# A change to a kernel

A Trainium2 kernel in raw Bass. Each change is traced through the code before it is run; then its result is given, and at the end why.

## The inputs

From the reference program:

~~~python
D_MODEL = 1024
BATCH = 1
SEQ = 256
DEPTH = 2
GRID_W = 64
CTX_LEN = 256
N_MIXERS = 2
DIFF_HEAD_DIM = 64
DIFF_HEADS = D_MODEL // (2 * DIFF_HEAD_DIM)
GQA_HEAD_DIM = 128
GQA_Q_HEADS = D_MODEL // GQA_HEAD_DIM
GQA_KV_HEADS = 2
GQA_GROUP = GQA_Q_HEADS // GQA_KV_HEADS
Q_BLOCK = 128
ROPE_THETA = 10000.0
N_GROUPS = 4
EXPERTS_PER_GROUP = 8
N_EXPERTS = N_GROUPS * EXPERTS_PER_GROUP
EXPERT_TOP_K = 2
EXPERT_HIDDEN = D_MODEL // 4
N_MOD = 6
LN_EPS = 1e-5
RMS_EPS = 1e-6
DEEPNORM_ALPHA = (2 * DEPTH) ** 0.25
DEEPNORM_BETA = (8 * DEPTH) ** -0.25
N_DIFF_LAYERS = (DEPTH + 1) // 2
N_GQA_LAYERS = DEPTH // 2
kernel_name = "hybrid_diffattn_gqa_hmoe_prefix_dit"
~~~

The reference program's inputs, by name, type and shape:

~~~text
x: float32 [1, 256, 1024]
c: float32 [1, 1024]
ctx: float32 [1, 256, 1024]
c_ctx: float32 [1024]
w_mod: float32 [2, 1024, 6144]
b_mod: float32 [2, 6144]
ln_mix_g: float32 [2, 1024]
ln_mix_b: float32 [2, 1024]
ln_ffn_g: float32 [2, 1024]
ln_ffn_b: float32 [2, 1024]
diff_w_qkv: float32 [1, 1024, 3072]
diff_w_o: float32 [1, 1024, 1024]
diff_lambda_q1: float32 [1, 64]
diff_lambda_k1: float32 [1, 64]
diff_lambda_q2: float32 [1, 64]
diff_lambda_k2: float32 [1, 64]
diff_subln_g: float32 [1, 128]
gqa_w_qkv: float32 [1, 1024, 1536]
gqa_w_o: float32 [1, 1024, 1024]
gqa_q_norm_g: float32 [1, 128]
gqa_k_norm_g: float32 [1, 128]
moe_w_group: float32 [2, 1024, 4]
moe_b_group: float32 [2, 4]
moe_w_router: float32 [2, 1024, 32]
moe_b_router: float32 [2, 32]
moe_w_gate: float32 [2, 4, 8, 1024, 256]
moe_w_up: float32 [2, 4, 8, 1024, 256]
moe_w_down: float32 [2, 4, 8, 256, 1024]
~~~

## The kernel

This version passes the check below. Parts that the changes do not touch are left out, as marked.

~~~python
from contextlib import ExitStack
import math
import numpy as np
import concourse.bass as bass
from concourse import mybir
F32 = mybir.dt.float32
I32 = mybir.dt.int32
BF16 = mybir.dt.bfloat16
ALU = mybir.AluOpType
ACT = mybir.ActivationFunctionType
AX = mybir.AxisListType.X
P = 128
D = 1024
KT = D // P
SEQ, CTX = 256, 256
DEPTH = 2
GRID_W = 64
TILES = (SEQ + CTX) // P
CTX_TILES = CTX // P
N_MOD = 6
DIFF_D = 64
GQA_D = 128
GQA_HEADS, GQA_KV = 8, 2
N_GROUPS, PER_GROUP = 4, 8
N_EXP = N_GROUPS * PER_GROUP
HID = D // 4
LN_EPS, RMS_EPS = 1e-5, 1e-6
ALPHA = (2 * DEPTH) ** 0.25
ROPE_THETA = 10000.0
CHUNK = 64
FAR = 65536
# ... lines 32 to 37 stand in the diff
C_ALL = C_MISC + 8
def constants():
    c = np.zeros((P, C_ALL), np.float32)
    c[:, C_ID:C_ID + P] = np.eye(P)
    c[:, C_TRI:C_TRI + P] = np.arange(P)[:, None] < np.arange(P)[None, :]
    for base, d in ((C_ROPE0, DIFF_D), (C_ROPE1, GQA_D)):
        n = np.arange(SEQ)
        axis_dim = d // 2
        inv = np.float32(ROPE_THETA) ** (-np.arange(0, axis_dim, 2, dtype=np.float32) / np.float32(axis_dim))
        pos = np.stack([n // GRID_W, n % GRID_W], -1).astype(np.float32)
        ang = pos[:, :, None] * inv.astype(np.float32)
        cos, sin = np.cos(ang), np.sin(ang)
        full_cos = np.stack([cos, cos], 2).reshape(SEQ, d)
        full_sin = np.stack([-sin, sin], 2).reshape(SEQ, d)
        for t in range(2):
            c[:, base + t * d:base + (t + 1) * d] = full_cos[t * P:(t + 1) * P]
# ... lines 54 to 56 left out
    c[:, C_MISC] = p
    c[:, C_MISC + 1] = FAR + p // CHUNK
    c[:, C_MISC + 2] = 4 * p
    for t in range(4):
        c[:, C_MISC + 4 + t] = 512 * t - FAR
    return c
def bc(ap, axis, n):
    shape = list(ap.shape)
    shape.insert(axis, n)
    return ap.unsqueeze(axis).broadcast_to(shape)
class Chain:
    def __init__(self, eng, sem, count):
        self.eng, self.sem, self.count = eng, sem, count
# ... lines 70 to 73 left out
class WeightStream:
# ... lines 75 to 78 left out
    def add(self, src):
        self.items.append(src)
        return len(self.items) - 1
    def load_until(self, sp, ring, last):
        while self.loaded < min(last, len(self.items)):
# ... lines 84 to 94 left out
    def level(self, n):
        return 16 * (self.first[n % UNITS] + n // UNITS + 1)
    def seal(self):
        self.first = list(self.fills)
def build(nc, a, consts, iota, out):
# ... lines 100 to 102 left out
    def lasting_sem(name):
        return ctx.enter_context(nc.semaphore(name))
    phase_sems = ExitStack()
    of_phases = []
    def sem(name):
        of_phases.append(phase_sems.enter_context(nc.semaphore(name)))
        return of_phases[-1]
# ... lines 110 to 120 left out
    cst = sb("cst", [P, C_ALL])
    cT = sb("cT", [P, KT, 2])
    small = sb("small", [P, 64])
    region = sb("region", [P, 19 * 1024])
    PS = ctx.enter_context(nc.psum_tensor("PS", [P, 8, 512], F32))
    ident = cst[:, C_ID:C_ID + P]
    tri = cst[:, C_TRI:C_TRI + P]
    table = sb("table", [1, 128], I32)
    y_dram = nc.dram_tensor("expert_rows", (4 * P * TILES, 512), F32, kind="Internal").ap()
    arrived = [lasting_sem(f"unit_arrived{i}") for i in range(UNITS)]
    unit_used = lasting_sem("unit_used")
    chain_sem = {e: lasting_sem(f"chain_{e}") for e in ("dve", "act", "pool")}
# ... lines 133 to 138 left out
    def reg(off, shape, dt=F32):
        n = int(np.prod(shape))
        v = region[:, off:off + (n if dt != BF16 else n // 2)]
        if dt != F32:
            v = v.bitcast(dt)
        if len(shape) == 1:
            return v
        names = "abcd"[:len(shape)]
        return v.rearrange(f"p ({' '.join(names)}) -> p {' '.join(names)}", **{m: s for m, s in zip(names, shape)})
    def mod_row(comp, cond, half):
        return 32 * (2 * (comp % 2) + half) + cond, comp // 2
    def spread_row(pe, bank, layer, row, third):
        sel = ident[:, row:row + 1].broadcast_to([P, P])
        return pe.matmul(PS[:, bank, :], sel, mods[:, layer, third, :], start=True, stop=True)
    def mod_units(ws, layer, third):
        return [ws.add(a["w_mod"][layer, k * P:(k + 1) * P, third * UNIT:(third + 1) * UNIT]) for k in range(KT)]
    def col_units(ws, w, c0):
        v = w.rearrange("(k p) c -> p k c", p=P)
        return [ws.add(v[:, 4 * h:4 * h + 4, c0:c0 + 512]) for h in range(2)]
# ... lines 158 to 162 left out
    def mod_third(pe, ws, units):
        for k, n in enumerate(units):
            pe.wait_ge(ws.arrived[n % UNITS], ws.level(n))
            for j in range(4):
                mm = pe.matmul(PS[32 * j:32 * j + 2, 7, :], cT[:, k, :], unit(ws, n)[:, 512 * j:512 * j + 512],
                               start=(k == 0), stop=(k == KT - 1))
# ... lines 169 to 184 left out
    s_rows = lasting_sem("norm_rows_in")
# ... lines 186 to 189 left out
    def copy_mods(act, layer, third):
        for j in range(4):
            ins = act.activation(mods[32 * j:32 * j + 2, layer, third, :], PS[32 * j:32 * j + 2, 7, :], ACT.Copy)
        return ins
    crow = reg(0, [P])
    with nc.Block() as block:
        @block.sync
        def _(sp):
            sp.dma_start(cst[:, :], consts).then_inc(s_in, 16)
# ... lines 199 to 216 left out
        def _(pe):
            pe.wait_ge(s_in, 80)
            pe.transpose(PS[:, 0, 0:16], crow[0:16, :], ident[0:16, 0:16]).then_inc(s_ct, 1)
# ... lines 220 to 222 left out
        def _(act):
            act.wait_ge(s_ct, 1)
            act.activation(cT[:, :, :].rearrange("p k c -> p c k"),
                           PS[:, 0, 0:16].rearrange("p (c k) -> p c k", c=2), ACT.Silu).then_inc(s_cs, 1)
            act.wait_ge(unit_used, KT)
# ... lines 228 to 230 left out
    def add_bias(layer, thirds, tag):
        s_b = sem(f"bias_in{tag}")
        brow = reg(0, [3, 512])
        with nc.Block() as block:
# ... lines 235 to 241 left out
            def _(dve):
                dve.wait_ge(s_b, 128)
                for j in range(4):
                    rows = mods[32 * j:32 * j + 2, layer, thirds[0]:thirds[-1] + 1, :]
                    dve.tensor_tensor(rows, rows, brow[32 * j:32 * j + 2, 0:len(thirds), :], ALU.add)
    O_HT = 0
    hT = reg(O_HT, [KT, 512])
    def modulated_columns(layer):
        modT = reg(16 * 1024, [4, P])
        modT1 = reg(16 * 1024 + 512, [4, P])
# ... lines 252 to 255 left out
        with nc.Block() as block:
            @block.tensor
            def _(pe):
                for b in range(4):
                    mm = pe.transpose(PS[:, 0, b * P:(b + 1) * P], mods[:, layer, 0, b * P:(b + 1) * P], ident)
                mm.then_inc(s_mt, 1)
                for k in range(KT):
                    if k >= 4:
                        pe.wait_ge(s_xte, k - 3)
                    for t in range(TILES):
                        mm = pe.transpose(PS[:, 1 + k % 4, t * P:(t + 1) * P], xres[:, t, k * P:(k + 1) * P], ident)
                    mm.then_inc(s_xt, 1)
            @block.vector
            def _(dve):
# ... lines 270 to 272 left out
                link(dve.tensor_scalar(modT1, modT, 1.0, None, ALU.add))
                for k in range(KT):
                    dve.wait_ge(s_xt, k + 1)
                    for cond in range(2):
                        s_col = mod_row(0, cond, k // 4)[0]
                        a_col = mod_row(1, cond, k // 4)[0]
                        ins = dve.tensor_scalar(hT[:, k, cond * 256:cond * 256 + 256],
                                                PS[:, 1 + k % 4, cond * 256:cond * 256 + 256],
                                                modT1[:, k % 4, a_col:a_col + 1], modT[:, k % 4, s_col:s_col + 1],
                                                ALU.mult, ALU.add)
                    ins.then_inc(s_xte, 1)
    qT0 = reg(4096, [4, 2, 512])
    kT0 = reg(8192, [4, 512])
    v0 = reg(10240, [TILES, 512])
    o0 = reg(12288, [TILES, D])
    pbuf = reg(16384, [2, 2, 512])
    aTb = reg(18432, [2, 512])
    def qkv0(hg):
# ... lines 291 to 305 left out
        with nc.Block() as block:
            @block.sync
            def _(sp):
                ws0.load_until(sp, ring, used[0] + 6 + 8 * sum(t is not None for t in third_of) + UNITS)
            @block.tensor
            def _(pe):
                def turn(i):
# ... lines 313 to 315 left out
                    for b in range(4):
                        mm = pe.transpose(PS[:, 4 + i % 2, b * P:(b + 1) * P], tmp[:, i % 2, b * P:(b + 1) * P], ident)
                    mm.then_inc(s_tr, 1)
                n_third = 0
                for i, (c, t) in enumerate(steps):
# ... lines 321 to 326 left out
                    for k in range(KT):
                        mm = pe.matmul(PS[:, i % 4, :], hT[:, k, t * P:(t + 1) * P], unit_cols(ws0, units, k),
                                       start=(k == 0), stop=(k == KT - 1))
# ... lines 330 to 332 left out
                    if t == TILES - 1:
                        pe.transpose(PS[:, 6, 0:P], ident, ident).then_inc(unit_used, 1)
                    if 2 <= i < 10:
                        turn(i - 2)
                    if t == TILES - 1 and third_of[c] is not None:
# ... lines 338 to 343 left out
            def _(act):
                def turn_copy(i):
# ... lines 346 to 348 left out
                    if c == 0:
                        if i == 0:
                            act.wait_ge(s_z, 1)
                        act.activation(qT0[0:64, :, 0, t * P:(t + 1) * P], bank[0:64], ACT.Copy)
                        act.activation(qT0[64:128, :, 1, t * P:(t + 1) * P], bank[64:128], ACT.Copy).then_inc(s_te, 1)
                    else:
                        act.activation(kT0[:, :, t * P:(t + 1) * P], bank, ACT.Copy).then_inc(s_te, 1)
                n_third = 0
                for i, (c, t) in enumerate(steps):
                    if not rotated[i]:
# ... lines 359 to 362 left out
                        act.activation(dst, PS[:, i % 4, :], ACT.Copy).then_inc(s_ae, 1)
                    if 2 <= i < 10:
                        turn_copy(i - 2)
                    if t == TILES - 1 and third_of[c] is not None:
# ... lines 367 to 382 left out
        used[0] += 6 + 8 * sum(t is not None for t in third_of)
    def rotate(dve, link, src, dst, tmp, d, base, t):
        cos = cst[:, base + t * d:base + (t + 1) * d]
        sin = cst[:, base + (2 + t) * d:base + (3 + t) * d]
# ... lines 387 to 393 left out
        for h in range(2):
            link(dve.tensor_tensor(t5[:, :, :, h, :], s5[:, :, :, 1 - h, :], bc(sn[:, :, h, :], 1, n), ALU.mult))
        link(dve.tensor_tensor(d3, s3, bc(cos, 1, n), ALU.mult))
        return dve.tensor_tensor(dst, dst, tmp, ALU.add)
    def attention(tag, iters, maps, q_of, k_of, v_of, keys_of, o_of, scale):
# ... lines 399 to 410 left out
        with nc.Block() as block:
            @block.tensor
            def _(pe):
# ... lines 414 to 421 left out
                def turn(i):
# ... lines 423 to 426 left out
                    for b in range(nk // P):
                        mm = pe.transpose(PS[:, 4 + i % 2, b * P:(b + 1) * P], pbuf[:, i % 2, 0, b * P:(b + 1) * P], ident)
# ... lines 429 to 446 left out
            def _(dve):
                link = dve_chain(dve)
                def maxima(i):
# ... lines 450 to 453 left out
                    link(dve.tensor_reduce(nb[:, i % 2, 0:maps], PS[:, 2 * (i % 2):2 * (i % 2) + maps, 0:nk], AX, ALU.max))
                    dve.tensor_scalar(nb[:, i % 2, 0:maps], nb[:, i % 2, 0:maps], -scale, None, ALU.mult).then_inc(s_nb, 1)
                def norm(i):
# ... lines 457 to 461 left out
                    if maps == 1:
                        dve.tensor_scalar(p0, p0, rs[:, b, 0:1], None, ALU.mult).then_inc(s_pn, 1)
                        return
                    p1 = pbuf[:, b, 1, 0:nk]
                    link(dve.tensor_scalar(p1, p1, rs[:, b, 1:2], small[:, 16:17], ALU.mult, ALU.mult))
                    dve.scalar_tensor_tensor(out=p0, in0=p0, scalar=rs[:, b, 0:1], in1=p1, op0=ALU.mult, op1=ALU.add)\
# ... lines 468 to 474 left out
            def _(act):
# ... lines 476 to 484 left out
                def turn_copy(i):
# ... lines 486 to 489 left out
                    act.activation(aTb[:, i % 2, 0:nk], PS[:, 4 + i % 2, 0:nk], ACT.Copy).then_inc(s_at, 1)
                def o_copy(i):
                    act.wait_ge(s_pv, i + 1)
                    act.activation(o_of(iters[i]), PS[:, 6 + i % 2, 0:P], ACT.Copy).then_inc(s_o, 1)
# ... lines 494 to 500 left out
    def diff_lambda():
# ... lines 502 to 505 left out
        rows = reg(18432, [4, DIFF_D])
        with nc.Block() as block:
# ... lines 508 to 514 left out
            def _(dve):
# ... lines 516 to 518 left out
                link(dve.tensor_tensor(r4[:, :, 0, :], r4[:, :, 0, :], r4[:, :, 1, :], ALU.mult))
                dve.tensor_reduce(small[:, 12:14], r4[:, :, 0, :], AX, ALU.add).then_inc(s_d, 1)
                dve.wait_ge(s_e, 1)
                link(dve.tensor_tensor(small[:, 16:17], small[:, 15:16], small[:, 14:15], ALU.subtract))
                dve.tensor_scalar(small[:, 16:17], small[:, 16:17], -init, None, ALU.add)
                dve.tensor_scalar(small[:, 21:22], small[:, 20:21], 1.0 - init, None, ALU.mult)
# ... lines 525 to 528 left out
    def turn_o(layer, tiles, o, oT):
        s_ss = sem(f"o_squares{layer}")
        s_dn = sem(f"o_scaled{layer}")
# ... lines 532 to 535 left out
        nt = len(tiles)
        ss = small[:, 24:24 + nt * 8].rearrange("p (t h) -> p t h", t=nt)
        junk = pbuf[:, 0, :, :]
        with nc.Block() as block:
# ... lines 540 to 545 left out
            def _(dve):
                link = dve_chain(dve)
                if layer == 0:
                    sqr = junk.rearrange("p a b -> p (a b)")
                    for t in range(nt):
                        link(dve.tensor_tensor(sqr, o[:, t, :], o[:, t, :], ALU.mult))
                        link(dve.tensor_reduce(ss[:, t, :], sqr.rearrange("p (h e) -> p h e", h=8), AX, ALU.add))
                    dve.tensor_scalar(ss, ss, 1.0 / P, RMS_EPS, ALU.mult, ALU.add).then_inc(s_vr, 1)
                    dve.wait_ge(s_sq, 1)
                    link(dve.reciprocal(ss, ss))
                    for t in range(nt):
                        o3 = o[:, t, :].rearrange("p (h e) -> p h e", h=8)
                        dve.tensor_tensor(o3, o3, bc(ss[:, t, :], 2, P), ALU.mult).then_inc(s_dn, 1)
                for t in range(nt):
                    for h in range(2):
# ... lines 561 to 564 left out
                        if layer == 0:
                            dve.tensor_scalar(dst, src, small[:, 21:22], None, ALU.mult).then_inc(s_te, 1)
# ... lines 567 to 569 left out
            def _(pe):
                for t in range(nt):
                    if layer == 0:
                        pe.wait_ge(s_dn, t + 1)
                    for h in range(2):
# ... lines 575 to 577 left out
                        for b in range(4):
                            mm = pe.transpose(PS[:, i % 4, b * P:(b + 1) * P],
                                              o[:, t, (4 * h + b) * P:(4 * h + b + 1) * P], ident)
                        mm.then_inc(s_tr, 1)
    def norm_tile(dve, link, y, t, stat, sem_var, sem_root, n):
        link(dve.tensor_tensor(y, y, PS[:, 0:2, :].rearrange("p a b -> p (a b)"), ALU.mult))
        link(dve.scalar_tensor_tensor(out=y, in0=xres[:, t, :], scalar=ALPHA, in1=y, op0=ALU.mult, op1=ALU.add))
        for h in range(2):
            last = dve.bn_stats(stat[:, 6 * h:6 * h + 6], y[:, 512 * h:512 * h + 512])
        link(last)
        link(dve.bn_aggr(stat[:, 12:14], stat[:, 0:12].rearrange("p (a b) -> p a b", a=2)))
        dve.tensor_scalar(stat[:, 14:15], stat[:, 13:14], LN_EPS, None, ALU.add).then_inc(sem_var, 1)
        dve.wait_ge(sem_root, n)
        link(dve.reciprocal(stat[:, 15:16], stat[:, 14:15]))
        link(dve.tensor_scalar(y, y, stat[:, 12:13], stat[:, 15:16], ALU.subtract, ALU.mult))
        link(dve.tensor_tensor(y, y, PS[:, 2:4, :].rearrange("p a b -> p (a b)"), ALU.mult))
        return dve.tensor_tensor(xres[:, t, :], y, PS[:, 4:6, :].rearrange("p a b -> p (a b)"), ALU.add)
    stat = small[:, 0:16]
    def project_o(layer, tiles, oT, units, ws):
# ... lines 597 to 601 left out
        s_dn = sem(f"ln_done{layer}")
        ybuf = reg(16384, [2, D])
        nt = len(tiles)
        with nc.Block() as block:
# ... lines 606 to 609 left out
            def _(pe):
                for comp_row in range(4):
                    mm = spread_row(pe, 2 + comp_row, layer, 32 * comp_row + 2, 0)
                for i, t in enumerate(tiles):
                    cond = int(t >= CTX_TILES)
                    for h in range(2):
# ... lines 616 to 620 left out
                        for k in range(KT):
                            mm = pe.matmul(PS[:, 6 + h, :], oT[:, k, i * P:(i + 1) * P], unit_cols(ws, units[h], k),
                                           start=(k == 0), stop=(k == KT - 1))
                        mm.then_inc(s_pr, 1)
                    if i == 0 or (t == CTX_TILES):
                        if i > 0:
                            pe.wait_ge(s_dn, i)
# ... lines 628 to 632 left out
            def _(act):
                for i in range(nt):
                    for h in range(2):
                        act.wait_ge(s_pr, 2 * i + h + 1)
                        if i >= 2:
                            act.wait_ge(s_dn, i - 1)
                        act.activation(ybuf[:, i % 2, 512 * h:512 * h + 512], PS[:, 6 + h, :], ACT.Copy).then_inc(s_pe, 1)
# ... lines 640 to 642 left out
            def _(dve):
                link = dve_chain(dve)
                for i, t in enumerate(tiles):
                    dve.wait_ge(s_pe, 2 * i + 2)
                    dve.wait_ge(s_gb, 1 if (layer == 1 or t < CTX_TILES) else 2)
                    norm_tile(dve, link, ybuf[:, i % 2, :], t, stat, s_vr, s_rt, i + 1).then_inc(s_dn, 1)
    h_tok = reg(0, [TILES, D])
    hTm = reg(4096, [KT, 512])
    wrt = reg(8192, [KT, 36])
    rbias = reg(8480, [36])
    XW = 2 * P * TILES + CHUNK
    xs = reg(9792, [KT, XW])
    sel = reg(4096, [TILES, 2 * P * TILES])
    O_L = 18496
    rank_v = reg(O_L, [TILES, N_EXP])
    place = reg(O_L + 128, [TILES, 2])
    gates = reg(O_L + 136, [TILES, 2])
    dest_b = reg(O_L + 144, [TILES, N_EXP], BF16)
# ... lines 661 to 666 stand in the diff
        s_tr = sem(f"ffn_turned{layer}")
        s_te = sem(f"ffn_turn_copied{layer}")
        s_w = sem(f"router_in{layer}")
        nt = len(tiles)
        conds = [0, 1] if layer == 0 else [1]
        with nc.Block() as block:
            @block.sync
            def _(sp):
                wr3 = wrt
                sp.dma_start(wr3[:, :, 0:N_GROUPS], a["moe_w_group"][layer].rearrange("(k p) g -> p k g", p=P)).then_inc(s_w, 16)
                sp.dma_start(wr3[:, :, N_GROUPS:36], a["moe_w_router"][layer].rearrange("(k p) g -> p k g", p=P)).then_inc(s_w, 16)
                sp.dma_start(rbias[:, 0:N_GROUPS], a["moe_b_group"][layer:layer + 1, :].broadcast_to([P, N_GROUPS])).then_inc(s_w, 16)
                sp.dma_start(rbias[:, N_GROUPS:36], a["moe_b_router"][layer:layer + 1, :].broadcast_to([P, N_EXP])).then_inc(s_w, 16)
                sp.wait_ge(s_w, 64)
            @block.tensor
            def _(pe):
# ... lines 683 to 688 left out
                for i in range(nt):
                    for h in range(2):
# ... lines 691 to 697 left out
                        for b in range(4):
                            mm = pe.transpose(PS[:, bank, b * P:(b + 1) * P], h_tok[:, i, (4 * h + b) * P:(4 * h + b + 1) * P], ident)
                        mm.then_inc(s_tr, 1)
            @block.vector
            def _(dve):
                link = dve_chain(dve)
                for i, t in enumerate(tiles):
# ... lines 705 to 708 left out
                    link(dve.scalar_tensor_tensor(out=h_tok[:, i, :], in0=scale_b, scalar=1.0, in1=xres[:, t, :],
                                                  op0=ALU.add, op1=ALU.mult))
                    dve.tensor_tensor(h_tok[:, i, :], h_tok[:, i, :], shift_b, ALU.add).then_inc(s_h, 1)
            @block.scalar
            def _(act):
                for i in range(nt):
                    for h in range(2):
# ... lines 716 to 718 left out
                        act.activation(hTm[:, 4 * h:4 * h + 4, i * P:(i + 1) * P],
                                       PS[:, bank, :].rearrange("p (b c) -> p b c", b=4), ACT.Copy).then_inc(s_te, 1)
    def moe_route(layer, tiles):
        nt = len(tiles)
# ... lines 723 to 732 left out
        def scratch(n, shape=None):
            v = region[:, 9792 + n_small[0]:9792 + n_small[0] + n]
            n_small[0] += n
            if shape is None:
# ... lines 737 to 749 left out
        on = scratch(128)
        off_b = scratch(32)
        col = scratch(8)
        thr = scratch(32)
        M, G = scratch(T_LEN), scratch(T_LEN)
        pad = scratch(T_LEN)
        tabf = scratch(128)
        dtmp = scratch(nt * 32, [nt, 32])
        iota8 = cst[:, C_IOTA:C_IOTA + 8]
        iota = cst[:, C_IOTA:C_IOTA + 512]
        pid = cst[:, C_MISC:C_MISC + 1]
        assert n_small[0] < 8704
        with nc.Block() as block:
            @block.tensor
            def _(pe):
                for t in range(nt):
                    for k in range(KT):
                        mm = pe.matmul(PS[:, 0, t * 36:(t + 1) * 36], hTm[:, k, t * P:(t + 1) * P], wrt[:, k, :],
                                       start=(k == 0), stop=(k == KT - 1))
# ... lines 769 to 782 left out
                pe.matmul(PS[0:1, 5, T_E:T_E + T_LEN], pid[0:32, :], M[0:32, :], start=True, stop=True)
                pe.matmul(PS[0:1, 5, T_OFF:T_OFF + T_LEN], col[0:32, 4:5], M[0:32, :], start=True, stop=True)
                pe.matmul(PS[0:1, 5, T_CB:T_CB + T_LEN], on[0:32, 0:1], G[0:32, :], start=True, stop=True)
                pe.matmul(PS[0:1, 5, T_N:T_N + 1], col[0:32, 1:2], on[0:32, 0:1], start=True, stop=True).then_inc(s_tb, 1)
# ... lines 787 to 791 left out
            def _(dve):
                link = dve_chain(dve)
                tt, ts = dve.tensor_tensor, dve.tensor_scalar
                def first_max(src, n, eq, best, idx, onehot):
                    link(dve.tensor_reduce(best, src, AX, ALU.max))
                    link(tt(eq, src, bc(best, 2, n), ALU.is_lt))
                    link(dve.scalar_tensor_tensor(out=eq, in0=eq, scalar=float(n), in1=bc(iota[:, 0:n], 1, nt),
                                                  op0=ALU.mult, op1=ALU.add))
                    link(dve.tensor_reduce(idx, eq, AX, ALU.min))
                    link(tt(onehot, bc(iota[:, 0:n], 1, nt), bc(idx, 2, n), ALU.is_equal))
                link(dve.memset(on, 1.0))
                dve.wait_ge(s_lg, 1)
                link(tt(lg, PS[:, 0, 0:nt * 36].rearrange("p (t c) -> p t c", t=nt), bc(rbias, 1, nt), ALU.add))
                first_max(lg[:, :, 0:4], 4, eq4, m4, g4, oh4)
                link(tt(ex[:, :, 0:4], lg[:, :, 0:4], bc(m4, 2, 4), ALU.subtract))
                link(tt(e_all, lg[:, :, 4:36].rearrange("p t (g e) -> p t g e", g=4), bc(oh4, 3, 8), ALU.mult))
                link(dve.tensor_reduce(esel, e_all.rearrange("p t g e -> p t e g"), AX, ALU.add))
                first_max(esel, 8, eq8, m8, i8, oh1)
                link(dve.scalar_tensor_tensor(out=es2, in0=oh1, scalar=-3.0e38, in1=esel, op0=ALU.mult, op1=ALU.add))
                first_max(es2, 8, eq8, m8b, i8b, oh2)
                tt(ex[:, :, 4], m8b, m8, ALU.subtract).then_inc(s_g1, 1)
                tt(E1, bc(oh4, 3, 8), bc(oh1, 2, 4), ALU.mult)
                link(tt(E2, bc(oh4, 3, 8), bc(oh2, 2, 4), ALU.mult))
                tt(E, E1, E2, ALU.add).then_inc(s_eh, 1)
                dve.wait_ge(s_g2, 1)
                link(dve.tensor_reduce(gs, ex[:, :, 0:4], AX, ALU.add))
                link(dve.reciprocal(gt, gs))
                link(ts(w1, ex[:, :, 4], 1.0, None, ALU.add))
                link(dve.reciprocal(w1, w1))
                link(tt(w1, w1, gt, ALU.mult))
                tt(gates[:, 0:nt, 0], w1, w1, ALU.max)
                tt(gates[:, 0:nt, 1], w1, ex[:, :, 4], ALU.mult)
                link(ts(dtmp, E2.rearrange("p t g e -> p t (g e)"), 2.0, cst[:, C_MISC + 2:C_MISC + 3], ALU.mult, ALU.add))
# ... lines 825 to 827 left out
                link(ts(col[0:32, 1:2], col[0:32, 0:1], 0.0, None, ALU.is_gt))
                link(ts(thr[0:32, 0:8], iota[0:32, 0:8], float(CHUNK), None, ALU.mult))
                link(ts(thr[0:32, 0:8], thr[0:32, 0:8], col[0:32, 0:1], None, ALU.is_lt))
                dve.tensor_reduce(col[0:32, 2:3], thr[0:32, 0:8], AX, ALU.add).then_inc(s_n, 1)
                link(dve.tensor_copy(rk, PS[:, 1, 0:nt * 32].rearrange("p (t e) -> p t e", t=nt)))
                E3 = E.rearrange("p t g e -> p t (g e)")
                link(dve.scalar_tensor_tensor(out=dtmp, in0=rk, scalar=1.0, in1=E3, op0=ALU.add, op1=ALU.mult))
                ts(rank_v[:, 0:nt, :], dtmp, -1.0, None, ALU.add)
                dve.wait_ge(s_pf, 1)
                link(dve.tensor_copy(off_b, PS[:, 3, 0:32]))
                link(dve.tensor_copy(col[0:32, 4:6], PS[0:32, 4, 0:2]))
                link(ts(M[0:32, :], iota[0:32, 0:T_LEN], col[0:32, 5:6], None, ALU.is_equal))
                link(ts(M[0:32, :], M[0:32, :], col[0:32, 1:2], None, ALU.mult))
                ts(G[0:32, :], iota[0:32, 0:T_LEN], col[0:32, 5:6], col[0:32, 2:3], ALU.is_gt, ALU.mult).then_inc(s_mm, 1)
                link(tt(rk, rk, bc(off_b, 1, nt), ALU.add))
                for j, Ej in enumerate((E1, E2)):
                    link(tt(dtmp, rk, Ej.rearrange("p t g e -> p t (g e)"), ALU.mult))
                    link(dve.tensor_reduce(place[:, 0:nt, j], dtmp, AX, ALU.add))
                dve.wait_ge(s_tb, 1)
                link(dve.memset(tabf[0:1, :], 0.0))
                for base in (T_E, T_OFF, T_CB):
                    link(dve.tensor_copy(tabf[0:1, base:base + T_LEN], PS[0:1, 5, base:base + T_LEN]))
                link(dve.tensor_copy(tabf[0:1, T_N:T_N + 1], PS[0:1, 5, T_N:T_N + 1]))
                link(ts(pad[0:1, :], iota[0:1, 0:T_LEN], tabf[0:1, T_N:T_N + 1], 0.0, ALU.subtract, ALU.max))
                link(tt(tabf[0:1, T_CB:T_CB + T_LEN], tabf[0:1, T_CB:T_CB + T_LEN], pad[0:1, :], ALU.add))
# ... lines 853 to 858 stand in the diff
        np_ = 2 * nt * P
        s_i = sem(f"iota_in{layer}")
        s_s = sem(f"places_onehot{layer}")
        s_x = sem(f"ordered{layer}")
        s_xe = sem(f"ordered_copied{layer}")
        io = ring[:, 0:1024]
        with nc.Block() as block:
            @block.sync
            def _(sp):
                sp.dma_start(io, iota).then_inc(s_i, 16)
                sp.wait_ge(s_i, 16)
            @block.vector
            def _(dve):
                link = dve_chain(dve)
                dve.wait_ge(s_i, 16)
                dve.memset(xs[:, :, np_:np_ + CHUNK], 0.0)
                for t in range(nt):
                    link(dve.tensor_scalar(sel[:, t, 0:np_], io[:, 0:np_], place[:, t, 0:1], None, ALU.is_equal))
                    dve.scalar_tensor_tensor(out=sel[:, t, 0:np_], in0=io[:, 0:np_], scalar=place[:, t, 1:2],
                                             in1=sel[:, t, 0:np_], op0=ALU.is_equal, op1=ALU.add).then_inc(s_s, 1)
            @block.tensor
            def _(pe):
                pe.wait_ge(s_s, nt)
                n = 0
                for k in range(KT):
# ... lines 884 to 892 left out
            def _(act):
                n = 0
                for k in range(KT):
                    for h in range(np_ // 512):
                        act.wait_ge(s_x, n + 1)
                        act.activation(xs[:, k, 512 * h:512 * h + 512], PS[:, n % 4, :], ACT.Copy).then_inc(s_xe, 1)
                        n += 1
    def moe_experts(layer, tiles):
        nt = len(tiles)
        gu_in = [sem(f"gate_up_in{layer}{u}") for u in range(XBUF)]
        dn_in = [sem(f"down_in{layer}{u}") for u in range(XBUF)]
        s_xc = sem(f"x_chunk{layer}")
        s_gu = sem(f"gate_up_done{layer}")
        s_ix = sem(f"rows_product{layer}")
        s_ir = sem(f"rows_ready{layer}")
        s_sg = sem(f"silu_done{layer}")
        s_hm = sem(f"hidden_ready{layer}")
        s_ht = sem(f"hidden_turned{layer}")
# ... lines 911 to 927 stand in the diff
        def buffers(u):
            b = 3 * UNIT * u
            gu = ring[:, b:b + 2 * UNIT].rearrange("p (w k f) -> p w k f", w=2, k=KT)
            return gu, ring[:, b + 2 * UNIT:b + 3 * UNIT].rearrange("p (k c) -> p k c", k=2)
        def entry(eng, base, r, u, hi):
            return eng.value_load(table[0:1, bass.ds(eng.snap(r * XBUF + (u + base)), 1)], min_val=0, max_val=hi)
        def rounds(eng):
            return eng.value_load(table[0:1, T_N:T_N + 1], min_val=1, max_val=N_EXP // XBUF)
        def within(value, most):
            return nc.s_assert_within(value, 0, most, skip_runtime_bounds_check_because=
                                      "an expert has as many steps as its tokens need, and its list ends in the table")
        with nc.Block() as block:
            @block.sync
            def _(sp):
                wg = a["moe_w_gate"][layer].rearrange("g e (k p) f -> p (g e) k f", p=P)
                wu = a["moe_w_up"][layer].rearrange("g e (k p) f -> p (g e) k f", p=P)
                wd = a["moe_w_down"][layer].rearrange("g e (k p) c -> p (g e) k c", p=P)
                with sp.Fori(0, rounds(sp)) as r:
# ... lines 946 to 1004 stand in the diff
                                              rank_v[:, 0:nt, bass.ds(e, 1)].broadcast_to([P, nt, CHUNK]),
                                              ALU.is_equal).then_inc(s_xc, 1)
                            dve.tensor_copy(dcol[:, :, 0:1], dest_b[:, 0:nt, bass.ds(e, 1)]).then_inc(s_xc, 1)
                            dve.wait_ge(s_ix, q + 1)
# ... lines 1009 to 1052 stand in the diff
        s_gb = sem(f"ffn_gate_spread{layer}")
        s_vr = sem(f"ffn_var{layer}")
        s_rt = sem(f"ffn_root{layer}")
        s_dn = sem(f"ffn_norm_done{layer}")
        s_out = sem(f"stored{layer}")
        yb = reg(0, [2, 2, D])
        with nc.Block() as block:
            @block.sync
            def _(sp):
                for i in range(nt):
                    if i >= 2:
                        sp.wait_ge(s_dn, i - 1)
                    src = y_dram[4 * i * P:4 * (i + 1) * P, :].rearrange("(p j) c -> p (j c)", j=4)
                    sp.dma_start(yb[:, i % 2].rearrange("p a b -> p (a b)"), src).then_inc(s_in2[i % 2], 16)
                    if i == min(1, nt - 1) and ws is not None:
                        ws.load_until(sp, ring, UNITS)
                if final:
                    for i in range(nt):
                        sp.wait_ge(s_dn, i + 1)
# ... lines 1072 to 1074 left out
            def _(pe):
                for j in range(4):
                    spread_row(pe, 2 + j, layer, 32 * j + 2, 1)
                for n, i in enumerate([0, 2] if layer == 0 else [0]):
                    if n:
                        pe.wait_ge(s_dn, i)
# ... lines 1081 to 1090 left out
            def _(dve):
                link = dve_chain(dve)
                for i, t in enumerate(tiles):
                    dve.wait_ge(s_in2[i % 2], 16 * (i // 2 + 1))
                    y0, y1 = yb[:, i % 2, 0, :], yb[:, i % 2, 1, :]
                    link(dve.tensor_scalar(y0, y0, gates[:, i, 0:1], None, ALU.mult))
                    link(dve.scalar_tensor_tensor(out=y0, in0=y1, scalar=gates[:, i, 1:2], in1=y0,
                                                  op0=ALU.mult, op1=ALU.add))
                    dve.wait_ge(s_gb, 1 if (layer == 1 or t < CTX_TILES) else 2)
                    link(norm_tile(dve, link, y0, t, stat, s_vr, s_rt, i + 1))
                    dve.memset(stat[:, 0:1], 0.0).then_inc(s_dn, 1)
    qT1 = reg(4096, [GQA_HEADS, SEQ])
    kT1 = reg(6144, [GQA_KV, 512])
    v1 = reg(7168, [TILES, 256])
    o1 = reg(12288, [2, D])
    def qkv1(ws, units):
# ... lines 1107 to 1114 left out
        tmp, tmp2, nrm = reg(16384, [2, 512]), reg(17408, [512]), reg(17920, [512])
        gain = reg(18432, [2, P])
        sqb = reg(18688, [512])
# ... lines 1118 to 1121 left out
        with nc.Block() as block:
# ... lines 1123 to 1128 left out
            def _(pe):
                def turn(i):
# ... lines 1131 to 1133 left out
                    for b in range(heads[i]):
                        mm = pe.transpose(PS[:, 4 + i % 2, b * P:(b + 1) * P], tmp[:, i % 2, b * P:(b + 1) * P], ident)
                    mm.then_inc(s_tr, 1)
                for i, (c, t) in enumerate(steps):
# ... lines 1138 to 1141 left out
                    for k in range(KT):
                        mm = pe.matmul(PS[:, i % 4, :], hT[:, k, t * P:(t + 1) * P], unit_cols(ws, units[c], k),
                                       start=(k == 0), stop=(k == KT - 1))
# ... lines 1145 to 1150 left out
            def _(act):
                def turn_copy(i):
# ... lines 1153 to 1156 left out
                    act.activation(dst, bank, ACT.Copy).then_inc(s_te, 1)
                for i, (c, t) in enumerate(steps):
                    act.wait_ge(s_mm, i + 1)
                    if c == 0:
                        act.activation(v1[:, t, :], PS[:, i % 4, 256:512], ACT.Copy)
# ... lines 1162 to 1172 left out
            def _(dve):
                link = dve_chain(dve)
                dve.wait_ge(s_g, 32)
                for i, (c, t) in enumerate(steps):
# ... lines 1177 to 1179 left out
                    link(dve.tensor_reduce(ssq[:, 0:n], sqb[:, 0:w].rearrange("p (h e) -> p h e", h=n), AX, ALU.add))
                    dve.tensor_scalar(ssq[:, 0:n], ssq[:, 0:n], 1.0 / P, RMS_EPS, ALU.mult, ALU.add).then_inc(s_vr, 1)
# ... lines 1182 to 1185 left out
                    link(dve.tensor_tensor(n3, PS[:, i % 4, 0:w].rearrange("p (h e) -> p h e", h=n), bc(ssq[:, 0:n], 2, P), ALU.mult))
# ... lines 1187 to 1190 left out
                    if not rot:
                        dve.tensor_tensor(dst.rearrange("p (h e) -> p h e", h=n), n3, g, ALU.mult).then_inc(s_ev, 1)
                        continue
                    link(dve.tensor_tensor(n3, n3, g, ALU.mult))
# ... lines 1195 to 1211 left out
    oT0 = reg(0, [KT, 512])
# ... lines 1213 to 1237 left out
    oT1 = reg(0, [KT, SEQ])
# ... lines 1239 to 1247 left out
def kernel(**inputs):
# ... lines 1249 to 1255 left out
    iota = _np.broadcast_to(_np.arange(1024, dtype=_np.float32), (128, 1024)).copy()
    for name, arr in [(n, inputs[n]) for n in _INS] + [("consts", consts), ("iota", iota)]:
# ... lines 1258 to 1261 left out
    build(nc, args, args["consts"], args["iota"], out)
    r = _run(nc, [arrays], core_ids=[0])
    return r.results[0]["out_0"]
~~~

## The check

Each version is built for the chip and then run in the instruction-level simulator with its race detector on. The run must end, and the outputs must be finite and agree with the reference within bounds. A version can fail by a data race, a semaphore race, a deadlock, NaN or inf, wrong values, a read of memory that it has not written, or a refusal by the build. The simulator fills memory that was never written with NaN and refuses most reads of bytes that still belong to an earlier tile.

## Change 1, to the kernel above

~~~diff
--- before.py
+++ after.py
@@ -32,6 +32,7 @@
 UNIT = 2048
 UNITS = 12
 XBUF = 4
+YBUF = 4
 C_ID, C_TRI, C_ROPE0, C_ROPE1 = 0, 128, 256, 256 + 256
 C_IOTA = C_ROPE1 + 512
 C_MISC = C_IOTA + 512
@@ -661,6 +662,7 @@
     T_LEN = 36
     T_E, T_OFF, T_CB = 0, T_LEN, 2 * T_LEN + XBUF - 1
     T_N = T_CB + T_LEN
+    T_ROUNDS = T_N + 1
     def moe_h(layer, tiles):
         s_sp = sem(f"ffn_spread{layer}")
         s_h = sem(f"ffn_h{layer}")
@@ -853,6 +855,13 @@
                 link(ts(thr[0:1, 0:32], iota[0:1, 0:32], float(XBUF), None, ALU.mult))
                 link(ts(thr[0:1, 0:32], thr[0:1, 0:32], tabf[0:1, T_N:T_N + 1], None, ALU.is_lt))
                 link(dve.tensor_reduce(tabf[0:1, T_N:T_N + 1], thr[0:1, 0:32], AX, ALU.add))
+                link(ts(pad[0:1, :], iota[0:1, 0:T_LEN], float(1.0 / XBUF), tabf[0:1, T_N:T_N + 1], ALU.mult, ALU.is_le))
+                link(tt(pad[0:1, :], pad[0:1, :], tabf[0:1, T_CB:T_CB + T_LEN], ALU.mult))
+                link(dve.tensor_reduce(pad[0:1, 0:1], pad[0:1, :], AX, ALU.max))
+                link(ts(thr[0:1, 0:32], iota[0:1, 0:32], float(YBUF), None, ALU.mult))
+                link(ts(thr[0:1, 0:32], thr[0:1, 0:32], pad[0:1, 0:1], None, ALU.is_lt))
+                link(dve.tensor_reduce(pad[0:1, 0:1], thr[0:1, 0:32], AX, ALU.add))
+                link(ts(tabf[0:1, T_ROUNDS:T_ROUNDS + 1], pad[0:1, 0:1], 2.0, None, ALU.max))
                 dve.tensor_copy(table[0:1, :], tabf[0:1, :])
     def moe_order(layer, tiles):
         nt = len(tiles)
@@ -911,17 +920,18 @@
         s_hc = sem(f"hiddenT_copied{layer}")
         s_dn = sem(f"down_done{layer}")
         s_y = sem(f"y_copied{layer}")
-        s_st = lasting_sem(f"y_stored{layer}")
+        s_st = [lasting_sem(f"y_stored{layer}{v}") for v in range(YBUF)]
         dv = sem(f"step_chain{layer}")
         s_fr = sem(f"y_free{layer}")
         s_tick = sem(f"store_begins{layer}")
+        s_zr = sem(f"stores_cleared{layer}")
         xc = reg(0, [KT, CHUNK])
         oneh = reg(512, [nt, CHUNK], BF16)
         dcol = reg(640, [nt, 2], BF16)
         sg, hm, hmT = reg(704, [P]), reg(832, [P]), reg(960, [P])
-        y = reg(1088, [512])
-        rowi = region[:, 1600:1601].bitcast(I32)
-        rowf = reg(1602, [1])
+        y = reg(1088, [YBUF * 512])
+        rowi = reg(1088 + YBUF * 512, [YBUF], I32)
+        rowf = reg(1088 + YBUF * 512 + YBUF, [1])
         rows_n = 4 * nt * P
         last_step = 2 * nt * P // CHUNK + N_EXP + XBUF
         iota = cst[:, C_IOTA:C_IOTA + 512]
@@ -946,59 +956,79 @@
                     for u in range(XBUF):
                         e = entry(sp, T_E, r, u, N_EXP - 1)
                         gu, dn = buffers(u)
-                        sp.wait_ge(s_dn, entry(sp, T_CB - XBUF + 1, r, u, last_step) + 1)
+                        free = sp.snap(entry(sp, T_CB - XBUF + 1, r, u, last_step) + 1)
+                        sp.wait_ge(s_gu, free)
                         sp.dma_start(gu[:, 0], wg[:, bass.ds(e, 1)].squeeze(1)).then_inc(gu_in[u], 16)
                         sp.dma_start(gu[:, 1], wu[:, bass.ds(e, 1)].squeeze(1)).then_inc(gu_in[u], 16)
+                        sp.wait_ge(s_dn, free)
                         sp.dma_start(dn, wd[:, bass.ds(e, 1)].squeeze(1)).then_inc(dn_in[u], 16)
             @block.tensor
             def _(pe):
                 for s in (s_gu, s_ht, s_dn):
                     pe.sem_inc(s, 1)
+                def rows_and_gate_up(q, gu):
+                    pe.wait_ge(s_xc, q * 3 + 3)
+                    pe.wait_ge(s_ir, q + 1)
+                    for t in range(nt):
+                        for j in range(2):
+                            mm = pe.matmul(PS[64 * j:64 * j + 64, 7, 0:2], oneh[:, t, :], dcol[:, t, :],
+                                           start=(t == 0), stop=(t == nt - 1))
+                    mm.then_inc(s_ix, 1)
+                    pe.wait_ge(s_hm, q + 1)
+                    for k in range(KT):
+                        for j in range(2):
+                            mm = pe.matmul(PS[64 * j:64 * j + 64, 0, 0:256], xc[:, k, :],
+                                           gu[:, :, k, P * j:P * j + P], start=(k == 0), stop=(k == KT - 1))
+                    mm.then_inc(s_gu, 1)
+                def down_before(q, dn):
+                    pe.wait_ge(s_hc, q)
+                    pe.wait_ge(s_y, q)
+                    for k in range(2):
+                        for j in range(2):
+                            mm = pe.matmul(PS[64 * j:64 * j + 64, 2, :], hmT[:, 64 * k:64 * k + 64],
+                                           dn[:, k, 512 * j:512 * j + 512], start=(k == 0), stop=(k == 1))
+                    mm.then_inc(s_dn, 1)
+                def turn_hidden(q):
+                    pe.wait_ge(s_hm, q + 2)
+                    pe.transpose(PS[:, 1, 0:P], hm, ident).then_inc(s_ht, 1)
                 with pe.Fori(0, rounds(pe)) as r:
+                    cb = [entry(pe, T_CB, r, u, last_step) for u in range(XBUF + 1)]
                     for u in range(XBUF):
                         gu, dn = buffers(u)
-                        first = entry(pe, T_CB, r, u, last_step)
-                        end = entry(pe, T_CB, r, u + 1, last_step)
-                        with pe.Fori(first, end) as q:
-                            pe.wait_ge(s_xc, q * 3 + 3)
-                            pe.wait_ge(s_ir, q + 1)
-                            for t in range(nt):
-                                for j in range(2):
-                                    mm = pe.matmul(PS[64 * j:64 * j + 64, 7, 0:2], oneh[:, t, :], dcol[:, t, :],
-                                                   start=(t == 0), stop=(t == nt - 1))
-                            mm.then_inc(s_ix, 1)
-                            pe.wait_ge(gu_in[u], r * 32 + 32)
-                            pe.wait_ge(s_hm, q + 1)
-                            for k in range(KT):
-                                for j in range(2):
-                                    mm = pe.matmul(PS[64 * j:64 * j + 64, 0, 0:256], xc[:, k, :],
-                                                   gu[:, :, k, P * j:P * j + P], start=(k == 0), stop=(k == KT - 1))
-                            mm.then_inc(s_gu, 1)
-                            pe.wait_ge(s_hm, q + 2)
-                            pe.transpose(PS[:, 1, 0:P], hm, ident).then_inc(s_ht, 1)
-                            pe.wait_ge(dn_in[u], r * 16 + 16)
-                            pe.wait_ge(s_hc, q + 1)
-                            pe.wait_ge(s_y, q + 1)
-                            for k in range(2):
-                                for j in range(2):
-                                    mm = pe.matmul(PS[64 * j:64 * j + 64, 2, :], hmT[:, 64 * k:64 * k + 64],
-                                                   dn[:, k, 512 * j:512 * j + 512], start=(k == 0), stop=(k == 1))
-                            mm.then_inc(s_dn, 1)
+                        _, dn_last = buffers((u - 1) % XBUF)
+                        pe.wait_ge(gu_in[u], r * 32 + 32)
+                        rows_and_gate_up(cb[u], gu)
+                        if u == 0:
+                            with pe.If(r > 0):
+                                down_before(cb[u], dn_last)
+                        else:
+                            down_before(cb[u], dn_last)
+                        turn_hidden(cb[u])
+                        pe.wait_ge(dn_in[u], r * 16 + 16)
+                        with pe.If(cb[u + 1] > cb[u] + 1):
+                            with pe.Fori(cb[u] + 1, cb[u + 1]) as q:
+                                rows_and_gate_up(q, gu)
+                                down_before(q, dn)
+                                turn_hidden(q)
+                down_before(entry(pe, T_CB, rounds(pe), 0, last_step), buffers(XBUF - 1)[1])
             @block.vector
             def _(dve):
+                dve.memset(rowi, FAR)
+                dve.memset(y, 0.0).then_inc(s_zr, 1)
+                for t in range(nt):
+                    dve.tensor_copy(dcol[:, t, 1:2], cst[:, C_MISC + 4 + t:C_MISC + 5 + t])
+                dve.wait_ge(s_zr, 1)
                 dve.sem_inc(s_ir, 1)
                 dve.sem_inc(s_hm, 1)
-                for t in range(nt):
-                    dve.tensor_copy(dcol[:, t, 1:2], cst[:, C_MISC + 4 + t:C_MISC + 5 + t])
                 with dve.Fori(0, rounds(dve)) as r:
+                    cb = [entry(dve, T_CB, r, u, last_step) for u in range(XBUF + 1)]
                     for u in range(XBUF):
                         e = entry(dve, T_E, r, u, N_EXP - 1)
                         off = entry(dve, T_OFF, r, u, 2 * nt * P - 1)
-                        first = entry(dve, T_CB, r, u, last_step)
-                        end = entry(dve, T_CB, r, u + 1, last_step)
-                        with dve.Fori(first, end) as q:
-                            slot0 = dve.snap(within((q - first) * CHUNK, nt * P - CHUNK))
+                        with dve.Fori(cb[u], cb[u + 1]) as q:
+                            slot0 = dve.snap(within((q - cb[u]) * CHUNK, nt * P - CHUNK))
                             at = dve.snap(within(off + slot0, 2 * nt * P))
+                            v = dve.snap(q % YBUF)
                             dve.wait_ge(s_gu, q + 1)
                             dve.tensor_copy(xc, xs[:, :, bass.ds(at, CHUNK)]).then_inc(s_xc, 1)
                             dve.tensor_tensor(oneh, bc(iota[:, bass.ds(slot0, CHUNK)], 1, nt),
@@ -1009,44 +1039,64 @@
                             dve.tensor_reduce(rowf, PS[:, 7, 0:2], AX, ALU.add).then_inc(dv, 1)
                             dve.wait_ge(dv, q + 1)
                             dve.wait_ge(s_fr, q + 1)
-                            dve.tensor_tensor(rowi, rowf, cst[:, C_MISC + 1:C_MISC + 2], ALU.add).then_inc(s_ir, 1)
+                            dve.tensor_tensor(rowi[:, bass.ds(v, 1)], rowf, cst[:, C_MISC + 1:C_MISC + 2], ALU.add)\
+                                .then_inc(s_ir, 1)
                             dve.wait_ge(s_sg, q + 1)
                             dve.wait_ge(s_ht, q + 1)
                             dve.tensor_tensor(hm, sg, PS[:, 0, P:2 * P], ALU.mult).then_inc(s_hm, 1)
+                dve.wait_ge(s_ir, entry(dve, T_CB, rounds(dve), 0, last_step) + 1)
+                dve.sem_inc(s_ir, 2 * YBUF)
             @block.scalar
             def _(act):
                 act.sem_inc(s_y, 1)
-                with act.Fori(0, rounds(act)) as r:
-                    for u in range(XBUF):
-                        first = entry(act, T_CB, r, u, last_step)
-                        end = entry(act, T_CB, r, u + 1, last_step)
-                        with act.Fori(first, end) as q:
-                            act.wait_ge(s_gu, q + 2)
-                            act.wait_ge(s_hm, q + 1)
-                            act.activation(sg, PS[:, 0, 0:P], ACT.Silu).then_inc(s_sg, 1)
-                            act.wait_ge(s_ht, q + 2)
-                            act.wait_ge(s_dn, q + 1)
-                            act.activation(hmT, PS[:, 1, 0:P], ACT.Copy).then_inc(s_hc, 1)
-                            act.wait_ge(s_dn, q + 2)
-                            act.wait_ge(s_fr, q + 1)
-                            act.activation(y, PS[:, 2, :], ACT.Copy).then_inc(s_y, 1)
+                total = entry(act, T_CB, rounds(act), 0, last_step)
+                def y_copy(v, q):
+                    act.wait_ge(s_dn, q + 1)
+                    act.wait_ge(s_fr, q)
+                    act.activation(y[:, bass.ds(v, 512)], PS[:, 2, :], ACT.Copy).then_inc(s_y, 1)
+                def hidden(q):
+                    act.wait_ge(s_gu, q + 2)
+                    act.wait_ge(s_hm, q + 1)
+                    act.activation(sg, PS[:, 0, 0:P], ACT.Silu).then_inc(s_sg, 1)
+                def turned_copy(q):
+                    act.wait_ge(s_ht, q + 2)
+                    act.activation(hmT, PS[:, 1, 0:P], ACT.Copy).then_inc(s_hc, 1)
+                act.wait_ge(s_zr, 1)
+                hidden(0)
+                turned_copy(0)
+                with act.Fori(1, total) as q:
+                    hidden(q)
+                    y_copy(act.snap((q - 1) % YBUF * 512), q)
+                    turned_copy(q)
+                y_copy(act.snap((total - 1) % YBUF * 512), total)
+                act.wait_ge(s_y, total + 1)
+                act.sem_inc(s_y, 2 * YBUF)
             @block.gpsimd
             def _(pool):
-                pool.sem_inc(s_fr, 1)
-                with pool.Fori(0, rounds(pool)) as r:
-                    for u in range(XBUF):
-                        first = entry(pool, T_CB, r, u, last_step)
-                        end = entry(pool, T_CB, r, u + 1, last_step)
-                        with pool.Fori(first, end) as q:
-                            stored, ready = pool.snap(q * 16 + 16), pool.snap(q + 2)
-                            pool.wait_ge(s_y, ready)
-                            pool.wait_ge(s_ir, ready)
-                            pool.sem_inc(s_tick, 1)
-                            pool.indirect_dma_start(y_dram[0:rows_n, :],
-                                                    bass.IndirectOffsetOnAxis(ap=rowi, axis=0), y, None,
-                                                    bounds_check=rows_n - 1, oob_is_err=False).then_inc(s_st, 16)
-                            pool.wait_ge(s_st, stored)
-                            pool.sem_inc(s_fr, 1)
+                pool.sem_inc(s_fr, YBUF)
+                def store(v, ready, done):
+                    pool.wait_ge(s_y, ready)
+                    pool.wait_ge(s_ir, ready)
+                    pool.sem_inc(s_tick, 1)
+                    pool.indirect_dma_start(y_dram[0:rows_n, :],
+                                            bass.IndirectOffsetOnAxis(ap=rowi[:, v:v + 1], axis=0),
+                                            y[:, 512 * v:512 * v + 512], None,
+                                            bounds_check=rows_n - 1, oob_is_err=False).then_inc(s_st[v], 16)
+                    if done is not None:
+                        pool.wait_ge(s_st[(v + 1) % YBUF], done)
+                        pool.sem_inc(s_fr, 1)
+                for v in range(YBUF):
+                    store(v, v + 2, 16 if v == YBUF - 1 else None)
+                n = pool.value_load(table[0:1, T_ROUNDS:T_ROUNDS + 1], min_val=2, max_val=-(-last_step // YBUF))
+                with pool.Fori(1, n) as w:
+                    for v in range(YBUF):
+                        ready = pool.snap(w * YBUF + (v + 2))
+                        done = pool.snap(w * 16 + (16 if v == YBUF - 1 else 0))
+                        store(v, ready, done)
+                last = pool.snap(n * 16)
+                for v in range(1, YBUF):
+                    pool.wait_ge(s_st[v], last)
+                    pool.sem_inc(s_fr, 1)
     def moe_combine(layer, tiles, ws, final):
         nt = len(tiles)
         s_in2 = [sem(f"rows_back{layer}{b}") for b in range(2)]
~~~

### Trace

1. Hunks in order.
 - `YBUF = 4`, and `T_ROUNDS = T_N + 1`.
 - The routing tail adds seven DVE operations on `pad`, `thr`, `tabf`.
 - `s_st` becomes four lasting semaphores and `s_zr` appears. `y` grows to 4 slots, `rowi` to 4 columns, and `rowf` moves.
 - SP waits on `s_gu` for gate/up buffers and on `s_dn` for down buffers.
 - PE delays the down product by one step (banks 7, 0, 2, 1).
 - DVE clears `rowi` and `y`, picks a `rowi` column by `q % YBUF`, and adds 8 to `s_ir` at the end.
 - ACT becomes a flat loop over `total`, adding 8 to `s_y` at the end.
 - Pool issues stores into four slots, `n` rounds of four.

2. Space. `y` covers words 1088 to 3135, `rowi` 3136 to 3139, `rowf` 3140. `xs` starts at 9792 and ends at 18496; `rank_v` starts there. `h_tok` (0 to 4095) is only read in earlier phases. No live overlap.

3. Table. `T_CB` = 75, `T_N` = 111, `T_ROUNDS` = 112, inside 128. Does `pad` find the total? It keeps CB[i] where i/4 <= rounds and takes the maximum; CB does not decrease, so the result is CB[4*rounds], with i at most 32 of 36. `thr` then counts 4*i < total, which is ceil(total/4), and `max` makes it at least 2. Every operation is linked, and the last precedes the copy to `table`. The upper bound is ceil(52/4) = 13. Correct.

4. Does the down delay line up? For step 0, PE does rows and gate/up, skips down under `pe.If(r > 0)`, then turns the hidden tile. Step 1 does gate/up(1), then down of step 0. `down_before(q)` waits `s_hc >= q` (copies 0..q-1) and `s_y >= q` (initial 1 plus copies 0..q-2), so `hmT` is ready and bank 2 is free. The first step of expert u uses `dn_last`, whose `dn_in` was awaited in that expert's own turn; inner steps use `dn`. The final call after the loop handles step total-1 with buffer 3. Every step has one down product.

5. Banks. `turn_hidden(q)` writes bank 1 after `s_hc >= q`, so the ACT copy q-1 is over. Bank 0 is rewritten after `s_hm >= q+1`, and hm(q-1) itself followed `s_sg`, covering both readers. Bank 7 is rewritten after `s_ir >= q+1`, which follows the DVE read. ACT reads bank 2 at `s_dn >= q+1`, and the next write needs the resulting `s_y`. No collision.

6. ACT operands. `sg` is rewritten after hm(q-1). `hmT` is rewritten in `turned_copy(q)` after `y_copy` waited for `s_dn >= q+1`, when the reader down(q-1) has ended. `hm` is rewritten after `s_ht >= q+1`, when transpose q-1 has ended. `xc` is rewritten after gate/up q-1.

7. Weight reload. For expert i, SP reads CB[i-3]; for i = 0 to 2 the entries 72 to 74 are zero from the memset of `tabf`. The last step of expert i-4 is CB[i-3]-1, after which `s_gu` and `s_dn` both reach CB[i-3]+1. Can SP block PE? That last down runs during expert i-3, whose gate/up load was issued in an earlier SP trip. No cycle.

8. Slots. `y_copy` for step m waits `s_fr >= m+1`, and `rowi` for step m waits the same. `s_fr` starts at 4, so m-3 frees are needed, stores 0..m-4. Pool after issuing store 3 waits `s_st[0] >= 16` and frees; after store 4 `s_st[1] >= 16`; after store 7 `s_st[0] >= 32`. Each wait names the right slot. Each semaphore has one store in flight, so 16 means landed, in accord with the Trainium skill's DMA page.

9. Deadlock at the first full ring? `rowi` 4 needs store 3, hence y 3, hence down(3), which PE runs after gate/up(4). Gate/up(4) needs `s_ir >= 5` (already made by `rowi` 3) and `s_hm >= 5`. ACT hidden(4) needs `s_hm >= 5`, and `y_copy(...,4)` needs `s_fr >= 4`, the initial value. It runs, store 3 goes, and one free arrives. Closed.

10. Tail. The largest `ready` is 4n+1. After the final increments `s_y` and `s_ir` are total+9. 4n is at most total+3, or 8 with total at least 4, so all are met. Both increments follow waits for total+1, so no genuine wait is met early. A surplus store repeats step m-4: same rows, same bytes, and that store was awaited after store m-1. Final waits cover slots 1 to 3 at 16n; slot 0 at 16n was awaited in the last trip.

11. Startup writes. The `y` memset increments `s_zr`, and ACT waits for it. `rowi` is cleared earlier on the same in-order DVE queue. With total at least 4, every slot is really written before its store. `dcol` column 1 precedes the `s_xc` increments on DVE.

12. Several stores in flight on DRAM. Do they name the same rows? Real steps carry distinct token, choice and half rows, and unused lanes hold an index of at least `FAR` less 512*3 or so, beyond `rows_n`, hence dropped. Padding experts are different: their `T_E` and `T_OFF` are 0, since `M` is masked by `col[...,1:2]`, so each repeats the first chunk of expert 0 when that expert has tokens. Two adjacent padding steps would then write identical rows with nothing ordering them. This needs at most 30 active experts with a count not ending at a multiple of four or one below it. Layer 1 has 512 picks over 32 experts, 16 each on average, and layer 0 twice that, so it is unlikely but depends on data. A detector that counts the whole `y_dram[0:rows_n]` for each indirect store would also object; the printed lines do not decide that.

13. Builder matters. `q % YBUF`, `pe.If`, five held `cb` values and `(total - 1) % YBUF` are new register expressions; the Trainium skill does not say anything against them. Dynamic slots stay in range: 3*512+512 = 2048.

14. Weighing. No certain fault appears. The riskiest access is the overlapped indirect store into `y_dram`; real steps are closed by distinct rows and by `pool.wait_ge(s_st[(v + 1) % YBUF], done)` for slot reuse. The residual risk is a DRAM race from padding experts or a coarse detector. The forecast is a pass.

Verdict before the run: it passes the check (chance of passing: 70 in 100).

### Result

The version passed the check.

## Why change 1 passed

A near version failed with a semaphore race:

~~~text
SemaphoreRace: Pool (I-4434) waits for semaphore $209 y_copied0 >= 36, which can be met by Activation (I-4361) (incremented it to 36) and also by Activation (I-4362) (incremented it to 44): on hardware the wait may pass after either.
~~~

From that version to this one:

~~~diff
--- before.py
+++ after.py
@@ -1045,4 +1045,5 @@
                             dve.wait_ge(s_ht, q + 1)
                             dve.tensor_tensor(hm, sg, PS[:, 0, P:2 * P], ALU.mult).then_inc(s_hm, 1)
+                dve.wait_ge(s_ir, entry(dve, T_CB, rounds(dve), 0, last_step) + 1)
                 dve.sem_inc(s_ir, 2 * YBUF)
             @block.scalar
@@ -1069,4 +1070,5 @@
                     turned_copy(q)
                 y_copy(act.snap((total - 1) % YBUF * 512), total)
+                act.wait_ge(s_y, total + 1)
                 act.sem_inc(s_y, 2 * YBUF)
             @block.gpsimd
~~~

The riskiest place is the tail of the ring. Pool runs whole rounds of `YBUF` stores, so ACT and DVE add `2 * YBUF` at the end to release the surplus ones. ACT's last real increment rides on the `activation` in `y_copy`; the surplus is a separate `act.sem_inc`. The Trainium skill's PSUM page says sequencer instructions do not wait for earlier engine instructions to complete.

`act.wait_ge(s_y, total + 1)` orders the two. In the near version the message gives Pool waiting for 36, met by an increment to 36 or by one to 44. `s_y` starts at 1 and gets one increment per step, so 36 is `total + 1` and `total` is 35; 44 is 36 + 8. Pool's wait is that of step 34, slot 34 % 4 = 2. Unordered, the 8 could take 35 to 43 and let Pool store that slot before the copy ended.

The added wait holds the 8 back until 36 stands. The DVE wait on `s_ir` does the same for `rowi`; no message shows that half failing (not run alone). The deciding rule comes from the message: a wait must not be satisfiable by an increment that it did not count and that is ordered neither after the wait nor after the increments that it counted.

On a chip. No chip run of this version is shown, and a pass in the simulator leaves that open.

The trace in hindsight. Step 10 decided it: "Both increments follow waits for total+1, so no genuine wait is met early". Its counts hold: with `total` 35, `n` is 9, the largest `ready` is 37, and the final value is 44.

Step 12 gives a bound that is true but loose: unused lanes hold "at least `FAR` less 512*3 or so". The `512 * t - FAR` term passes through the one-hot product, so an unused lane gives 0 plus `FAR + p // CHUNK`: 65536 or 65537. They are dropped either way. Step 7 says that the gate/up load of expert i-3 "was issued in an earlier SP trip"; for `u` = 3 that expert is `u` = 0 of the same `r`, so its load comes earlier in the same trip, and the conclusion stands.

The pass settles step 12's doubt about a coarse detector and, for these inputs, adjacent padding steps; other routings are not run. It also settles step 13, which rested on a guess about the builder.

To carry over. Where a bare `sem_inc` tops up a semaphore after engine instructions on the same queue have incremented it, and another engine waits on it for less than the full count, check that a wait or an explicit drain on the queue first shows the last engine increment done, or that the `sem_inc` is ordered after the other engine's waits for those increments.
